# A change to a kernel

A Trainium2 kernel in Tile for eight cores. Each change is traced through the code before it is run; then its result is given, and at the end why.

## The inputs

From the reference program:

~~~python
D_MODEL = 1024
BATCH = 1
SEQ = 1024
DEPTH = 1
D_MIX = D_MODEL
CONV_WIDTH = D_MIX // 2
CONV_K = 3
ATTN_HEADS = 8
HEAD_DIM = 64
ATTN_WIDTH = ATTN_HEADS * HEAD_DIM
IDX_HEADS = 8
IDX_DIM = 64
TOPK_MAX = 256
Q_BLOCK = 128
GROUP_DIM = 64
N_GROUPS = D_MIX // GROUP_DIM
NORM_EPS = 1e-6
NEG_INF = -1e30
IN_SPLIT_SIZES = (CONV_WIDTH, CONV_WIDTH, CONV_WIDTH, CONV_WIDTH,
                  ATTN_WIDTH, ATTN_WIDTH, ATTN_WIDTH, ATTN_WIDTH,
                  IDX_HEADS * IDX_DIM, IDX_DIM, IDX_HEADS)
IN_COLS = sum(IN_SPLIT_SIZES)
kernel_name = "hybrid_shortconv_dsa_alibi_adaln"
_drawn_inputs = setup_float32
def setup_float32(seed: int = 0) -> dict:
    key = jax.random.key(0)
    ks = jax.random.split(key, 12)
    f32 = jnp.float32
    x = jax.random.normal(ks[0], (BATCH, SEQ, D_MODEL), f32)
    c = jax.random.normal(ks[1], (BATCH, D_MODEL), f32)
    w_ada = jax.random.normal(ks[2], (DEPTH, D_MODEL, 3 * D_MODEL), f32) * (0.5 * D_MODEL ** -0.5)
    b_ada = jax.random.normal(ks[3], (DEPTH, 3 * D_MODEL), f32) * 0.02
    w_in = jax.random.normal(ks[4], (DEPTH, D_MODEL, IN_COLS), f32) * (D_MODEL ** -0.5)
    conv_w = jax.random.normal(ks[5], (DEPTH, CONV_K, CONV_WIDTH), f32) * (CONV_K ** -0.5)
    conv_b = jax.random.normal(ks[6], (DEPTH, CONV_WIDTH), f32) * 0.02
    idx_k_gain = 1.0 + 0.02 * jax.random.normal(ks[7], (DEPTH, IDX_DIM), f32)
    idx_k_bias = 0.02 * jax.random.normal(ks[8], (DEPTH, IDX_DIM), f32)
    mix_norm_gain = 1.0 + 0.02 * jax.random.normal(ks[9], (DEPTH, D_MIX), f32)
    w_out = jax.random.normal(ks[10], (DEPTH, D_MIX, D_MODEL), f32) * (D_MIX ** -0.5)
    final_gain = 1.0 + 0.02 * jax.random.normal(ks[11], (D_MODEL,), f32)
    return {"x": x, "c": c, "w_ada": w_ada, "b_ada": b_ada, "w_in": w_in,
            "conv_w": conv_w, "conv_b": conv_b, "idx_k_gain": idx_k_gain,
            "idx_k_bias": idx_k_bias, "mix_norm_gain": mix_norm_gain,
            "w_out": w_out, "final_gain": final_gain}
def setup_float32(seed=0):
    import zlib
    import numpy as np
    out = dict(_drawn_inputs(seed))
    spreads = {}
    factors = {'conv_b': 8.0,
     'idx_k_gain': 4.777,
     'idx_k_bias': 5.523,
     'mix_norm_gain': 8.0,
     'final_gain': 2.824}
    for name, (base, spread) in spreads.items():
        noise = np.random.default_rng([zlib.crc32(name.encode()), seed]).standard_normal(out[name].shape)
        drawn = base * np.exp(spread * noise) if base else spread * noise
        out[name] = __import__('jax').numpy.asarray(drawn.astype(out[name].dtype))
    for name, factor in factors.items():
        out[name] = (out[name] * factor).astype(out[name].dtype)
    return out
def setup_inputs():
    return {k: jnp.asarray(v).astype(jnp.bfloat16) for k, v in setup_float32(0).items()}
~~~

## The kernel

This version passes the check below.

~~~python
from contextlib import ExitStack
import numpy as np
from statistics import NormalDist
import ml_dtypes
from concourse import bass, mybir
from concourse.replica_groups import get_cc_xor_peer_info
A = mybir.AluOpType
F = mybir.ActivationFunctionType
BF = mybir.dt.bfloat16
F32 = mybir.dt.float32
X = mybir.AxisListType.X
SH = ("core_a", "core_b", "hbm")
NB = ml_dtypes.bfloat16
WIN = 24
K = 256
TG = K - WIN / 2 - 0.5
SECANT_AT = (1, 3, 4)
STEPS = [0.9, 0.6, 0.9, 0.5, 0.5]
SLOW, FAST = 0.3, 2.0
NIT = len(STEPS) + 1
def input_shard_spec():
    return {
        "w_ada": (None, None, SH),
        "b_ada": (None, SH),
        "conv_w": (None, None, SH),
        "conv_b": (None, SH),
        "w_out": (None, SH, None),
        "mix_norm_gain": (None, SH),
    }
def _consts():
    i = np.arange(128)
    j, t = i // 16, i % 16
    mats = [np.eye(128, dtype=np.float32)]
    for d in (1, 2):
        same = np.zeros((128, 128), np.float32)
        prev = np.zeros((128, 128), np.float32)
        wrap = np.zeros((128, 128), np.float32)
        for p in range(128):
            if t[p] >= d:
                same[p - d, p] = 1
            else:
                tt = t[p] - d + 16
                prev[16 * j[p] + tt, p] = 1
                if j[p] > 0:
                    wrap[16 * (j[p] - 1) + tt, p] = 1
        mats += [same, prev, wrap]
    mats = np.stack(mats, 1).astype(NB)
    slopes = np.array([2.0 ** -(h + 1) for h in range(8)])
    s = np.arange(1024)
    kaug = np.zeros((4, 8, 1024), np.float32)
    kaug[0] = slopes[:, None] * (s // 8 * 8)
    kaug[1] = slopes[:, None] * (s % 8)
    kaug[2:] = 1.0
    caus = np.zeros((8, 128, 1024), np.float32)
    qaug = np.zeros((8, 4, 8, 128), np.float32)
    NS = 8 + WIN + 1
    scal = np.zeros((8, 128, NS), np.float32)
    for r in range(8):
        q = 128 * j + 16 * r + t
        tie = -(s + 0x1F00).astype(np.uint16).view(NB).astype(np.float32)
        caus[r] = np.where(s[None] <= q[:, None], tie[None], -1e30)
        caus[r, 0:64, 512:] = 0.0
        qaug[r, 0:2] = 1.0
        qaug[r, 2] = -slopes[:, None] * (q // 8 * 8)
        qaug[r, 3] = -slopes[:, None] * (q % 8)
        for p in range(128):
            n = q[p] + 1.0
            z = NormalDist().inv_cdf(1 - TG / n) if n > TG + 1 else -2.2
            z = min(max(z, -2.2), 2.5)
            act = q[p] >= K
            scal[r, p, 0] = z if act else 0.0
            scal[r, p, 1] = 1.0 / (n * NormalDist().pdf(z))
            scal[r, p, 2] = 0.0 if act else -1e20
            scal[r, p, 3] = min(n, K)
            scal[r, p, 8:] = -999.0
            if act:
                scal[r, p, 9:] = K - np.arange(1, WIN + 1) - TG
            else:
                scal[r, p, 8] = n - TG
    return mats, kaug.astype(NB), caus.astype(NB), qaug.astype(NB), scal
def kernel(tc, ins, outs):
    nc = tc.nc
    G = [list(range(8))]
    V, P, C, PE, SY = nc.vector, nc.gpsimd, nc.scalar, nc.tensor, nc.sync
    mats_n, kaug_n, caus_n, qaug_n, scal_n = _consts()
    NS = scal_n.shape[-1]
    mats_d = nc.inline_tensor(mats_n, name="cmats")
    kaug_d = nc.inline_tensor(kaug_n, name="ckaug")
    caus_d = nc.inline_tensor(caus_n, name="ccaus")
    qaug_d = nc.inline_tensor(qaug_n, name="cqaug")
    scal_d = nc.inline_tensor(scal_n, name="cscal")
    x, c, w_ada, b_ada, w_in = ins["x"], ins["c"], ins["w_ada"], ins["b_ada"], ins["w_in"]
    pid = nc.partition_id()
    def after(ins_, dep, sync=True):
        cls = mybir.DependencyClass.Sync if sync else mybir.DependencyClass.NoSync
        tc.add_manual_dep(ins_.ins, dep.ins.name, mybir.DependencyInfo(cls, mybir.DependencyReason.DATA), reason="order")
    with tc.sbuf_pool(name="sb", bufs=1) as sb, tc.sbuf_pool(name="wk", bufs=6) as wk, \
            tc.psum_pool(name="ps", bufs=6) as psp, tc.psum_pool(name="pp", bufs=2) as ppp, \
            ExitStack() as stack, \
            tc.manual_schedule(engines={mybir.EngineType.DVE, mybir.EngineType.Pool, mybir.EngineType.SP, mybir.EngineType.PE, mybir.EngineType.Activation}):
        T = lambda shape, dt, name, tag=None: sb.tile(shape, dt, name=name, tag=tag or name)
        PS = lambda name, shape=[128, 512], dt=F32: psp.tile(shape, dt, name=name, tag="s")
        PO = lambda name, shape=[128, 512], dt=F32: ppp.tile(shape, dt, name=name, tag="o")
        stg = T([11, 128], BF, "stg")
        SY.dma_start(out=stg[0:8], in_=c[0].rearrange("(k p) -> k p", p=128))
        mats = T([128, 7, 128], BF, "mats")
        SY.dma_start(out=mats[:, 0], in_=mats_d[:, 0])
        SY.dma_start(out=stg[8:11], in_=b_ada[0].rearrange("(k p) -> k p", p=128))
        wada = T([128, 8, 384], BF, "wada")
        wav = w_ada[0].rearrange("(k p) n -> p k n", p=128)
        SY.dma_start(out=wada[:, 0:5], in_=wav[:, 0:5])
        SY.dma_start(out=wada[:, 5:8], in_=wav[:, 5:8])
        xo = T([128, 1024], BF, "xo")
        xv = x[0].rearrange("(j r t) d -> j r t d", j=8, r=8)
        SY.dma_start(out=xo[:], in_=xv[:, bass.ds(pid, 1)])
        widx = T([128, 8, 584], BF, "widx")
        wiv = w_in[0].rearrange("(k p) n -> p k n", p=128)[:, :, 4096:4680]
        SY.dma_start(out=widx[:, :, 512:584], in_=wiv[:, :, 512:584])
        SY.dma_start(out=widx[:, 0:4, 0:512], in_=wiv[:, 0:4, 0:512])
        wtail = SY.dma_start(out=widx[:, 4:8, 0:512], in_=wiv[:, 4:8, 0:512])
        stg2 = T([2, 128], BF, "stg2")
        for n, nm in enumerate(("idx_k_gain", "idx_k_bias")):
            SY.dma_start(out=stg2[n:n + 1].rearrange("o (a b) -> o a b", a=2), in_=ins[nm][0:1, :].unsqueeze(1).broadcast_to([1, 2, 64]))
        scal = T([128, NS], F32, "scal")
        SY.dma_start(out=scal[:], in_=scal_d[bass.ds(pid, 1)].rearrange("o p f -> (o p) f"))
        wcol = T([128, 8, 8, 64], BF, "wcol")
        order = [4, 5, 6, 7, 0, 1, 2, 3]
        wv = w_in[0].rearrange("(k p) n -> p k n", p=128)[:, :, 0:4096].rearrange("p k (g r c) -> p k g r c", g=8, r=8)
        def load_w(n):
            return SY.dma_start(out=wcol[:, :, n], in_=wv[:, :, order[n], bass.ds(pid, 1)].rearrange("p k o c -> p k (o c)"))
        load_w(0), load_w(1)
        wo = T([128, 1024], BF, "wo")
        gcv = T([128, 1], BF, "gcv")
        caus = T([128, 1024], BF, "caus")
        SY.dma_start(out=caus[:], in_=caus_d[bass.ds(pid, 1)].rearrange("o p f -> (o p) f"))
        SY.dma_start(out=wo[:], in_=ins["w_out"][0])
        SY.dma_start(out=gcv[:], in_=ins["mix_norm_gain"][0].unsqueeze(1))
        ident = mats[:, 0]
        wrm = T([128, 512], BF, "wrm")
        P.memset(wrm[:], 0.0)
        ones = T([128, 128], BF, "ones")
        P.memset(ones[:], 1.0)
        nhalf = T([128, 8], F32, "nhalf")
        P.memset(nhalf[:], -0.5)
        phalf = T([128, 1], F32, "phalf")
        P.memset(phalf[:], 0.5)
        S = T([128, 1024], F32, "S")
        P.memset(S[0:64, 512:1024], -1e30)
        vst = T([128, 8, 65], BF, "vst")
        P.memset(vst[:, :, 64:65], 1.0)
        tm = T([128, WIN + 1], F32, "tm")
        P.memset(tm[:, 0:1], -1e29)
        Pt = T([128, 8, 8, 128], BF, "Pt")
        oall = [T([128, 7, 512], BF, f"oall{q}") for q in range(2)]
        for o in oall:
            V.memset(o[:], 0.0)
        md = T([128, 8, 3], F32, "md")
        kia = T([128, 8, 2, 128], BF, "kia")
        halls = [T([128, 8, 4, 128], BF, f"hall{q}") for q in range(2)]
        kall = T([68, 8, 1024], BF, "kall")
        qall = T([68, 8, 128], BF, "qall")
        vall = T([128, 8, 8, 65], BF, "vall")
        yrc = T([128, 8, 64], BF, "yrc")
        yra = T([64, 8, 128], BF, "yra")
        wout = T([128, 8, 1024], BF, "wout")
        cc = stack.enter_context(tc.collective(replica_groups=G, sems=10, shared_outs=[
            md[:], kia[:], halls[0][:], halls[1][:], kall[:], qall[:], vall[:], yra[:], yrc[:], wout[:]]))
        nsem = iter(cc.sems)
        def gather(dst, src):
            sem = next(nsem)
            inc = cc.remote_dma_broadcast_einops(dst, src, remote_sem=sem, repeat="R p f -> S p R f")
            return lambda: cc.wait_inc(sem, inc, acquire=[dst])
        def alltoall(dst, src):
            sem = next(nsem)
            inc = cc.remote_dma_broadcast_einops(dst, src, remote_sem=sem, rearrange="R p S f -> S p R f")
            return lambda: cc.wait_inc(sem, inc, acquire=[dst])
        def warm(n, rhs, lhs=None):
            d = PS("wrmp")
            for i in range(n):
                PE.matmul(d[:], ones[:] if lhs is None else lhs, rhs, start=True, stop=True)
        for j in range(1, 8):
            P.memset(Pt[:, j, :, 0:16 * j], 0.0)
        warm(4, wrm[:])
        pt = PS("pt", [128, 11], BF)
        PE.transpose(pt[:], stg[:], ident[0:11, 0:11])
        th8 = T([128, 8], F32, "th8")
        C.activation(out=th8[:], in_=pt[:, 0:8], func=F.Tanh, scale=0.5)
        ca32 = T([128, 8], F32, "ca32")
        V.scalar_tensor_tensor(out=ca32[:], in0=th8[:], scalar=1.0, in1=pt[:, 0:8], op0=A.add, op1=A.mult)
        ca = T([128, 8, 2], BF, "ca")
        V.tensor_copy(out=ca[:, :, 0], in_=ca32[:])
        V.tensor_tensor(out=ca[:, :, 1], in0=ca32[:], in1=ca[:, :, 0], op=A.subtract)
        bT = T([128, 3], F32, "bT")
        V.tensor_copy(out=bT[:], in_=pt[:, 8:11])
        idf = T([128, 128], F32, "idf")
        P.tensor_copy(out=idf[:], in_=ident)
        sq = T([128, 1024], BF, "sq")
        st1 = T([128, 8], F32, "st1")
        C.activation(out=sq[:, 0:512], in_=xo[:, 0:512], func=F.Square, accum_out=st1[:, 0:1])
        V.scalar_tensor_tensor(out=sq[:, 512:1024], in0=xo[:, 512:1024], scalar=1.0, in1=xo[:, 512:1024], op0=A.mult, op1=A.mult, accum_out=st1[:, 6:7])
        warm(4, wrm[:], ident)
        pm = PS("pm", [128, 3, 2])
        for g in range(3):
            for k in range(8):
                PE.matmul(pm[:, g], wada[:, k, 128 * g:128 * g + 128], ca[:, k], start=(k == 0), stop=(k == 7))
        mod = T([128, 3], F32, "mod")
        V.scalar_tensor_tensor(out=bT[:], in0=pm[:, :, 0], scalar=0.5, in1=bT[:], op0=A.mult, op1=A.add)
        modi = V.scalar_tensor_tensor(out=mod[:], in0=pm[:, :, 1], scalar=0.5, in1=bT[:], op0=A.mult, op1=A.add)
        after(wtail, modi)
        gather(md[:], mod[:])()
        mdv = md[:].rearrange("p a b -> p (a b)")
        warm(9, xo[:, 0:512])
        def rstd_of(dst, src, inv_n, w, E=V):
            E.tensor_scalar(out=dst, in0=src, scalar1=inv_n, scalar2=1e-6, op0=A.mult, op1=A.add)
            P.tensor_tensor(out=dst, in0=dst, in1=nhalf[:, 0:w], op=A.pow)
        V.tensor_tensor(out=st1[:, 0:1], in0=st1[:, 0:1], in1=st1[:, 6:7], op=A.add)
        rstd_of(st1[:, 1:2], st1[:, 0:1], 1.0 / 1024, 1)
        rd = T([128, 2, 128], BF, "rd")
        V.tensor_scalar(out=rd[:, 0], in0=ident, scalar1=st1[:, 1:2], scalar2=None, op0=A.mult)
        V.scalar_tensor_tensor(out=rd[:, 1], in0=ident, scalar=st1[:, 1:2], in1=rd[:, 0], op0=A.mult, op1=A.subtract)
        sc1 = T([128, 8], F32, "sc1")
        hhi = T([128, 8, 128], BF, "hhi")
        hlo = T([128, 8, 128], BF, "hlo")
        h32 = T([128, 8, 128], F32, "h32")
        pxs = []
        for kk in range(2):
            for nm in ("pxA", "pxV"):
                px = PS(nm, [128, 4, 128])
                pxs.append(px)
                for k in range(4):
                    for u in range(2):
                        PE.matmul(px[:, k], xo[:, 512 * kk + 128 * k:512 * kk + 128 * k + 128], rd[:, u], start=(u == 0), stop=(u == 1))
        V.tensor_scalar(out=sc1[:], in0=mdv[:, 8:16], scalar1=1.0, scalar2=None, op0=A.add)
        for k in range(8):
            pxA, pxV = pxs[2 * (k // 4)], pxs[2 * (k // 4) + 1]
            C.activation(out=hhi[:, k], in_=pxA[:, k % 4], func=F.Identity, scale=sc1[:, k:k + 1], bias=mdv[:, k:k + 1])
            V.tensor_scalar(out=h32[:, k], in0=pxV[:, k % 4], scalar1=sc1[:, k:k + 1], scalar2=mdv[:, k:k + 1], op0=A.mult, op1=A.add)
            if k % 2:
                (V if k == 7 else P).tensor_tensor(out=hlo[:, k - 1:k + 1], in0=h32[:, k - 1:k + 1], in1=hhi[:, k - 1:k + 1], op=A.subtract)
            if k == 3:
                hw0 = gather(halls[0][:].rearrange("p r k i -> p r (k i)"), hhi[:, 0:4].rearrange("p k i -> p (k i)"))
        pkw = PS("pkw", [128, 72])
        pqi = PS("pqi")
        for k in range(8):
            PE.matmul(pkw[:], hhi[:, k], widx[:, k, 512:584], start=(k == 0), stop=False)
            PE.matmul(pqi[:], hhi[:, k], widx[:, k, 0:512], start=(k == 0), stop=False)
        pt2 = PS("pt2", [128, 2], BF)
        PE.transpose(pt2[:], stg2[:], ident[0:2, 0:2])
        stT = T([128, 2], F32, "stT")
        C.copy(out=stT[:], in_=pt2[:])
        for k in range(8):
            PE.matmul(pkw[:], hlo[:, k], widx[:, k, 512:584], start=False, stop=(k == 7))
        for k in range(8):
            PE.matmul(pqi[:], hlo[:, k], widx[:, k, 0:512], start=False, stop=(k == 7))
        bn = T([128, 6], F32, "bn")
        mvv = T([128, 4], F32, "mvv")
        V.bn_stats(out=bn[:], in_=pkw[:, 0:64])
        V.bn_aggr(out=mvv[:, 0:2], in_=bn[:])
        rstd_of(mvv[:, 2:3], mvv[:, 1:2], 1.0, 1)
        wsg = T([128, 8], F32, "wsg")
        wab = T([128, 8], F32, "wab")
        V.tensor_scalar(out=wsg[:], in0=pkw[:, 64:72], scalar1=0.0, scalar2=2.0, op0=A.is_ge, op1=A.mult)
        V.tensor_scalar(out=wsg[:], in0=wsg[:], scalar1=-1.0, scalar2=None, op0=A.add)
        V.tensor_tensor(out=wab[:], in0=pkw[:, 64:72], in1=wsg[:], op=A.mult)
        kn = T([128, 2, 64], F32, "kn")
        V.tensor_scalar(out=kn[:], in0=pkw[:, 0:64].unsqueeze(1).broadcast_to([128, 2, 64]), scalar1=mvv[:, 0:1], scalar2=mvv[:, 2:3], op0=A.subtract, op1=A.mult)
        pkA = PS("pkA")
        pkV = PS("pkV")
        hown = lambda k: halls[k // 4][:, :, k % 4]
        pqk = [PO("pqk", [128, 4, 128]) for _ in range(2)]
        qkq = [(half, k) for kk in range(2) for half in range(2) for k in range(4 * kk, 4 * kk + 4)]
        def qk_some(n):
            for half, k in qkq[:n]:
                PE.matmul(pqk[half][:], wcol[:, k, 0:2].rearrange("p a b -> p (a b)"), hown(k)[:, 4 * half:4 * half + 4], start=(k == 0), stop=(k == 7))
            del qkq[:n]
        for pk in (pkA, pkV):
            PE.transpose(pk[:, 0:128], kn[:].rearrange("p a b -> p (a b)"), idf[:])
        hw0()
        qk_some(8)
        kim = T([128, 2, 128], BF, "kim")
        k32 = T([128, 128], F32, "k32")
        C.activation(out=kim[:, 0], in_=pkA[:, 0:128], func=F.Identity, scale=stT[:, 0:1], bias=stT[:, 1:2])
        V.tensor_scalar(out=k32[:], in0=pkV[:, 0:128], scalar1=stT[:, 0:1], scalar2=stT[:, 1:2], op0=A.mult, op1=A.add)
        kimi = V.tensor_tensor(out=kim[:, 1], in0=k32[:], in1=kim[:, 0], op=A.subtract)
        kw_ = gather(kia[:].rearrange("p r u i -> p r (u i)"), kim[:].rearrange("p u i -> p (u i)"))
        hw1 = gather(halls[1][:].rearrange("p r k i -> p r (k i)"), hhi[:, 4:8].rearrange("p k i -> p (k i)"))
        kw_()
        hw1()
        lw = load_w(2)
        after(lw, kimi)
        for n in (3, 5, 6, 4, 7):
            load_w(n)
        SY.dma_start(out=mats[:, 1:7], in_=mats_d[:, 1:7])
        cw = T([128, 4, 64], BF, "cw")
        SY.dma_start(out=cw[:, 0:3].rearrange("p a b -> p (a b)"), in_=ins["conv_w"][:].rearrange("o k c -> o (k c)").broadcast_to([128, 192]))
        fg = T([128, 1024], BF, "fg")
        SY.dma_start(out=fg[:], in_=ins["final_gain"][:].unsqueeze(0).broadcast_to([128, 1024]))
        SY.dma_start(out=cw[:, 3], in_=ins["conv_b"][0:1, :].broadcast_to([128, 64]))
        SY.dma_start(out=kall[64:68], in_=kaug_d[:])
        SY.dma_start(out=qall[64:68], in_=qaug_d[bass.ds(pid, 1)].rearrange("o a h i -> (o a) h i"))
        wsp = T([128, 4], F32, "wsp")
        wap = T([128, 4], F32, "wap")
        qi = T([128, 8, 2, 64], BF, "qi")
        pq3 = pqi[:].rearrange("p (h d) -> p h d", h=8)
        C.copy(out=qi[:, :, 0], in_=pq3)
        v42 = lambda ap: ap.rearrange("p (a b) -> p a b", b=2)
        V.tensor_tensor(out=qi[:, :, 1], in0=pq3, in1=qi[:, :, 0], op=A.subtract)
        for dst, src in ((wsp, wsg), (wap, wab)):
            P.tensor_copy(out=dst[64:128], in_=v42(src[64:128])[:, :, 0])
            P.tensor_copy(out=dst[0:64], in_=v42(src[64:128])[:, :, 1])
        gh = T([128, 8], BF, "gh")
        gl = T([128, 8], BF, "gl")
        P.tensor_copy(out=gh[:], in_=mdv[:, 16:24])
        P.tensor_tensor(out=gl[:], in0=mdv[:, 16:24], in1=gh[:], op=A.subtract)
        gd = T([128, 2, 8, 128], BF, "gd")
        for n, g_ in enumerate((gh, gl)):
            P.tensor_tensor(out=gd[:, n], in0=ident.unsqueeze(1).broadcast_to([128, 8, 128]), in1=g_[:].unsqueeze(2).broadcast_to([128, 8, 128]), op=A.mult)
        gcf = T([128, 1], F32, "gcf")
        P.tensor_copy(out=gcf[:], in_=gcv[:])
        gate = T([128, 1024], F32, "gate", "wada")
        wg = T([128, 1024], BF, "wg")
        def fold(half):
            hs = slice(512 * half, 512 * half + 512)
            pg = PS("pg")
            for n in range(2):
                PE.matmul(pg[:], ones[:], gd[:, n, 4 * half:4 * half + 4], start=(n == 0), stop=(n == 1))
            C.activation(out=gate[:, hs], in_=pg[:], func=F.Identity, scale=gcf[:, 0:1])
            P.tensor_tensor(out=wg[:, hs], in0=gate[:, hs], in1=wo[:, hs], op=A.mult)
        pqT = PS("pqT", [128, 8, 128], BF)
        for h in range(8):
            PE.transpose(pqT[:, h], qi[:, h].rearrange("p a b -> p (a b)"), ident)
        qiT = T([128, 8, 128], BF, "qiT")
        qiP = T([128, 4, 2, 64], BF, "qiP")
        V.tensor_copy(out=qiT[:], in_=pqT[:])
        pqT4 = pqT[:].rearrange("p (a b) i -> p a b i", b=2)
        C.copy(out=qiP[:, :, 0], in_=pqT4[:, :, 1, 64:128])
        C.copy(out=qiP[:, :, 1], in_=pqT4[:, :, 0, 64:128])
        Pk = T([128, 512], F32, "Pk")
        acc = T([128, 8], F32, "acc")
        V.memset(acc[:], 0.0)
        kiv = kia[:].rearrange("p r u (j t) -> p u j r t", t=16)
        slo, spk = [caus[:, 0:512]], [caus[:, 512:1024]]
        kT = T([64, 1024], BF, "kT")
        qT = T([64, 8, 128], BF, "qT")
        kTv = kT[:].rearrange("p (j r t) -> p r j t", j=8, r=8)
        def score(q, k4, w, acc_=None):
            ps = PS("ps")
            for u in range(2):
                PE.matmul(ps[:], q, kiv[:, u, k4:k4 + 4], start=(u == 0), stop=(u == 1))
            R = wk.tile([128, 512], F32, name="R")
            C.activation(out=R[:], in_=ps[:], func=F.Relu, scale=w, accum_out=acc_)
            return R
        def add(R, w, dst, src):
            V.scalar_tensor_tensor(out=dst, in0=R[:], scalar=w, in1=src, op0=A.mult, op1=A.add)
        lower = lambda h: score(qiT[:, h], 0, wab[:, h:h + 1], acc[:, h:h + 1])
        packed = lambda p: score(qiP[:, p].rearrange("p a b -> p (a b)"), 4, wap[:, p:p + 1])
        Sl, Su = S[:, 0:512], S[64:128, 512:1024]
        addl = lambda h, R: add(R, wsg[:, h:h + 1], Sl, Sl if h else caus[:, 0:512])
        addp = lambda p, R: add(R, wsp[:, p:p + 1], Pk[:], Pk[:] if p else caus[:, 512:1024])
        sst = T([128, 8], F32, "sst")
        j8 = T([128, 8], F32, "j8")
        XU = T([128, 512], F32, "XU", "h32")
        Sb = T([128, 1024], BF, "Sb")
        t0, zsd, inv, sd2 = sst[:, 0:1], sst[:, 1:2], sst[:, 2:3], sst[:, 3:4]
        for h in range(6):
            addl(h, lower(h))
        R6 = lower(6)
        R7 = lower(7)
        qk_some(2)
        addp(0, packed(0))
        V.scalar_tensor_tensor(out=j8[:], in0=acc[:], scalar=1.0, in1=acc[:], op0=A.mult, op1=A.mult, accum_out=sd2)
        V.scalar_tensor_tensor(out=j8[:], in0=acc[:], scalar=-1.0 / 512, in1=wsg[:], op0=A.mult, op1=A.mult, accum_out=t0)
        V.tensor_scalar(out=sd2, in0=sd2, scalar1=2.141 / 512 ** 2, scalar2=1e-30, op0=A.mult, op1=A.max)
        P.tensor_tensor(out=sd2, in0=sd2, in1=phalf[:], op=A.pow)
        qk_some(2)
        addp(1, packed(1))
        qk_some(2)
        addp(2, packed(2))
        V.tensor_tensor(out=zsd, in0=sd2, in1=scal[:, 0:1], op=A.mult)
        V.scalar_tensor_tensor(out=inv, in0=sd2, scalar=STEPS[0], in1=scal[:, 1:2], op0=A.mult, op1=A.mult)
        qk_some(2)
        addp(3, packed(3))
        C.copy(out=XU[64:128], in_=Pk[0:64])
        V.tensor_tensor(out=t0, in0=t0, in1=zsd, op=A.subtract)
        addl(6, R6)
        V.tensor_tensor(out=Su, in0=Pk[64:128], in1=XU[64:128], op=A.add)
        C.activation(out=Sb[:, 512:1024], in_=S[:, 512:1024], func=F.Identity, bias=t0)
        addl(7, R7)
        V.tensor_scalar(out=Sb[:, 0:512], in0=Sl, scalar1=t0, scalar2=None, op0=A.add)
        tk = T([128, 16], F32, "tk")
        c_ = lambda i: tk[:, i:i + 1]
        t = scal[:, 2:3]
        e, ep, cl, a_, b_, m_ = c_(0), c_(1), c_(2), c_(3), c_(4), c_(5)
        jb = T([128, 1024], BF, "jb")
        for it in range(NIT):
            ec = (e, ep)[it % 2]
            eo = (ep, e)[it % 2]
            V.tensor_scalar(out=jb[:], in0=Sb[:], scalar1=t, scalar2=-TG, op0=A.is_ge, op1=A.add, accum_out=ec)
            if it == NIT - 1:
                break
            m = STEPS[it]
            if it in SECANT_AT:
                V.tensor_scalar(out=a_, in0=ec, scalar1=b_, scalar2=1 - 1 / FAST, op0=A.mult, op1=A.min)
                V.tensor_scalar(out=a_, in0=a_, scalar1=1 - 1 / SLOW, scalar2=-1.0, op0=A.max, op1=A.add)
                V.reciprocal(out=a_, in_=a_)
                V.scalar_tensor_tensor(out=inv, in0=inv, scalar=-m, in1=a_, op0=A.mult, op1=A.mult)
            V.scalar_tensor_tensor(out=c_(7), in0=ec, scalar=inv, in1=t, op0=A.mult, op1=A.add)
            t = c_(7)
            if it + 1 in SECANT_AT:
                V.reciprocal(out=b_, in_=ec)
        tmp = T([128, 1024], F32, "tmp", "widx")
        V.scalar_tensor_tensor(out=tmp[:], in0=jb[:], scalar=-2e30, in1=S[:], op0=A.mult, op1=A.add)
        for w in range(0, WIN, 8):
            V.max(out=tm[:, 1 + w:9 + w], in_=tmp[:])
            if w + 8 < WIN:
                V.match_replace(out=tmp[:], in_to_replace=tm[:, 1 + w:9 + w], in_values=tmp[:], imm_value=-2e30)
        dth = c_(8)
        jt = T([128, WIN + 1], F32, "jt")
        V.scalar_tensor_tensor(out=jt[:], in0=scal[:, 8:NS], scalar=ec, in1=tm[:], op0=A.is_equal, op1=A.mult, accum_out=dth)
        mb = T([128, 1024], BF, "mb")
        for half in range(2):
            V.tensor_scalar(out=mb[:, 512 * half:512 * half + 512], in0=S[:, 512 * half:512 * half + 512], scalar1=dth, scalar2=None, op0=A.is_ge)
        for half in range(2):
            fold(half)
        for half in range(2):
            C.copy(out=kTv[:, 4 * half:4 * half + 4], in_=pqk[half][64:128].rearrange("p r (j t) -> p r j t", t=16))
        gather(kall[0:64], kT[:])()
        for half in range(2):
            C.mul(out=qT[:, 4 * half:4 * half + 4], in_=pqk[half][0:64], mul=0.125)
        alltoall(qall[0:64], qT[:])()
        vT = T([64, 1024], BF, "vT")
        saz = T([64, 8, 128], BF, "saz")
        nat = lambda ap, half: ap.rearrange("p r (j t) -> p j r t", t=16)[:, 4 * half:4 * half + 4]
        for half in range(2):
            pvz = PS("pvz")
            for k in range(8):
                hn = halls[k // 4][:].rearrange("p r k (j t) -> p k j r t", t=16)[:, k % 4, 4 * half:4 * half + 4]
                PE.matmul(pvz[:], wcol[:, k, 2:4].rearrange("p a b -> p (a b)"), hn, start=(k == 0), stop=(k == 7))
            C.copy(out=vT[:, 512 * half:512 * half + 512], in_=pvz[0:64])
            zin = pvz[64:128].rearrange("p (j r t) -> p j r t", r=8, t=16)
            C.activation(out=nat(saz[:], half), in_=zin, func=F.Silu)
        alltoall(yra[:], saz[:])()
        prj = T([128, 8, 4, 64], BF, "prj", "kia")
        def project(r):
            pp = PS("pp", [128, 256])
            for k in range(8):
                PE.matmul(pp[:], hown(k)[:, r], wcol[:, k, 4:8].rearrange("p a b -> p (a b)"), start=(k == 0), stop=(k == 7))
            C.copy(out=prj[:, r].rearrange("p a b -> p (a b)"), in_=pp[:])
        u = T([128, 8, 64], BF, "u")
        uw = T([128, 3, 8, 64], BF, "uw")
        szc = T([128, 8, 64], BF, "szc")
        bch = lambda ap: ap.unsqueeze(1).broadcast_to([128, 2, 64])
        def conv_in(q):
            rr = slice(2 * q, 2 * q + 2)
            C.activation(out=szc[:, rr], in_=prj[:, rr, 3], func=F.Silu)
            P.tensor_tensor(out=u[:, rr], in0=prj[:, rr, 1], in1=prj[:, rr, 2], op=A.mult)
            for n in range(3):
                P.tensor_tensor(out=uw[:, n, rr], in0=u[:, rr], in1=bch(cw[:, n]), op=A.mult)
        def logits(j):
            w = 128 - 16 * j
            for b in range(2):
                lg = PS("lg")
                for h in range(4):
                    PE.matmul(lg[:, h * w:h * w + w], kall[:, 4 * b + h, 128 * j:128 * j + 128], qall[:, 4 * b + h, 16 * j:128], start=True, stop=True)
                C.activation(out=Pt[:, j, 4 * b:4 * b + 4, 16 * j:128], in_=lg[:, 0:4 * w].rearrange("p (h w) -> p h w", h=4), func=F.Exp)
        project(0)
        pv = PS("pv", [128, 8, 64], BF)
        for j in range(8):
            PE.transpose(pv[:, j], vT[:, 128 * j:128 * j + 128], ident[0:64, 0:64])
        C.copy(out=vst[:, :, 0:64], in_=pv[:])
        gather(vall[:].rearrange("p h j d -> p h (j d)"), vst[:].rearrange("p j d -> p (j d)"))()
        gather(wout[:], wg[:])()
        for r in range(1, 8):
            project(r)
            if r % 2:
                conv_in(r // 2)
        for j in range(5):
            logits(j)
        pc = PS("pc", [128, 8, 64])
        PE.matmul(pc[:], ident, uw[:, 2], start=True, stop=False)
        PE.matmul(pc[:], ident, cw[:, 3].unsqueeze(1).broadcast_to([128, 8, 64]), start=False, stop=False)
        for dlt in (1, 2):
            b0 = 1 + 3 * (dlt - 1)
            PE.matmul(pc[:], mats[:, b0], uw[:, 2 - dlt], start=False, stop=False)
            PE.matmul(pc[:, 1:8], mats[:, b0 + 1], uw[:, 2 - dlt, 0:7], start=False, stop=False)
            PE.matmul(pc[:, 0:1], mats[:, b0 + 2], uw[:, 2 - dlt, 7:8], start=False, stop=(dlt == 2))
        for j in range(5, 8):
            logits(j)
        mT = T([128, 8, 128], BF, "mT")
        for half in range(2):
            pmT = PS("pmT", [128, 4, 128], BF)
            for j in range(4):
                PE.transpose(pmT[:, j], mb[:, 512 * half + 128 * j:512 * half + 128 * j + 128], ident)
            if half == 0:
                C.copy(out=mT[:, 0:4], in_=pmT[:])
            else:
                V.tensor_copy(out=mT[:, 4:8], in_=pmT[:])
        pcs = T([128, 8, 64], F32, "pcs", "Pk")
        C.copy(out=pcs[:], in_=pc[:])
        lnj = T([128, 1], F32, "lnj")
        C.activation(out=lnj[:], in_=phalf[:], func=F.Sqrt)
        epsb = T([128, 1], F32, "epsb")
        P.memset(epsb[:], 1e-6)
        yc = T([128, 8, 64], F32, "yc")
        yq = T([128, 8, 64], F32, "yq", "caus")
        gs = T([128, 8], F32, "gs")
        P.tensor_tensor(out=yc[:], in0=pcs[:], in1=prj[:, :, 0], op=A.mult)
        for g in range(8):
            C.activation(out=yq[:, g], in_=yc[:, g], func=F.Square, accum_out=gs[:, g:g + 1])
        C.activation(out=gs[:], in_=gs[:], func=F.Sqrt, scale=1.0 / 64, bias=epsb[:])
        ys = T([128, 8, 64], F32, "ys", "tmp2")
        P.tensor_tensor(out=ys[:], in0=yc[:], in1=szc[:], op=A.mult)
        pcnt = PS("pcnt", [128, 32])
        for j in range(8):
            PE.matmul(pcnt[:, 0:1], mT[:, j], ones[:, 0:1], start=(j == 0), stop=(j == 7))
        chk = T([128, 17], BF, "chk")
        po = [PO("po", [128, 4, 65]) for _ in range(2)]
        for b in range(2):
            PE.matmul(po[b][:].rearrange("p a b -> p (a b)"), ones[:], wrm[:, 0:260], start=True, stop=False)
        o2 = T([128, 8, 64], F32, "o2")
        sm = T([128, 8], F32, "sm")
        go = T([128, 8], F32, "go")
        y2 = T([128, 8, 64], BF, "y2")
        for j in range(8):
            V.tensor_tensor(out=Pt[:, j, :, 16 * j:128], in0=Pt[:, j, :, 16 * j:128], in1=mT[:, j, 16 * j:128].unsqueeze(1).broadcast_to([128, 8, 128 - 16 * j]), op=A.mult)
            for h in range(8):
                PE.matmul(po[h // 4][:, h % 4], Pt[:, j, h], vall[:, h, j], start=False, stop=(j == 7 and h % 4 == 3))
            if j == 4:
                V.reciprocal(out=gs[:], in_=gs[:])
                P.tensor_tensor(out=szc[:], in0=ys[:], in1=gs[:].unsqueeze(2).broadcast_to([128, 8, 64]), op=A.mult)
                alltoall(yrc[:], szc[:])()
                stack.close()
                c2 = stack.enter_context(tc.collective(replica_groups=G, sems=2, shared_outs=[o[:] for o in oall]))
        C.activation(out=o2[:, 0:4], in_=po[0][:, :, 0:64], func=F.Square)
        C.activation(out=o2[:, 4:8], in_=po[1][:, :, 0:64], func=F.Square)
        for b in range(2):
            V.tensor_copy(out=sm[:, 4 * b:4 * b + 4], in_=po[b][:, :, 64])
        P.tensor_scalar(out=chk[:, 0:8], in0=sm[:], scalar1=1e-15, scalar2=None, op0=A.is_ge)
        sm2 = T([128, 8], F32, "sm2")
        V.scalar_tensor_tensor(out=sm2[:], in0=sm[:], scalar=64e-6, in1=sm[:], op0=A.mult, op1=A.mult)
        V.tensor_reduce(out=go[:], in_=o2[:], axis=X, op=A.add)
        V.tensor_tensor(out=go[:], in0=go[:], in1=sm2[:], op=A.add)
        P.tensor_scalar(out=chk[:, 8:16], in0=go[:], scalar1=1e37, scalar2=None, op0=A.is_le)
        gr = T([128, 8], F32, "gr")
        C.activation(out=gr[:], in_=go[:], func=F.Sqrt, scale=1.0 / 64)
        V.reciprocal(out=gr[:], in_=gr[:])
        yT = T([128, 8, 128], BF, "yT")
        def new_pw():
            pw = [PS("pw") for _ in range(2)]
            for half in range(2):
                PE.matmul(pw[half][:], ident, xo[:, 512 * half:512 * half + 512], start=True, stop=False)
            return pw
        def proj(pw, ks, half):
            for k in ks:
                PE.matmul(pw[half][:], yT[:, k], wout[:, k, 512 * half:512 * half + 512], start=False, stop=(k == ks[-1]))
        def attn_t(b, y2):
            pya = PS("pya", [128, 2, 128], BF)
            for k in range(2):
                PE.transpose(pya[:, k], y2[:, 4 * b + 2 * k:4 * b + 2 * k + 2].rearrange("p a b -> p (a b)"), ident)
            return pya
        def attn_gate(b, pya):
            yv = yra[:, 4 * b:4 * b + 4].rearrange("p (k u) i -> p u k i", u=2)
            for uu in range(2):
                V.tensor_tensor(out=yT[64 * uu:64 * uu + 64, 4 + 2 * b:6 + 2 * b], in0=pya[64 * uu:64 * uu + 64], in1=yv[:, uu], op=A.mult)
        om = [T([128, 512], BF, f"om{q}") for q in range(2)]
        def finish(pw):
            for half in range(2):
                C.activation(out=sq[:, 512 * half:512 * half + 512], in_=pw[half][:], func=F.Square, accum_out=st1[:, 2 + half:3 + half])
                if half == 0:
                    V.tensor_scalar(out=st1[:, 4:5], in0=st1[:, 2:3], scalar1=1.0 / 1024, scalar2=1e-6, op0=A.mult, op1=A.add)
            C.activation(out=st1[:, 5:6], in_=st1[:, 3:4], func=F.Sqrt, scale=1.0 / 1024, bias=st1[:, 4:5])
            V.reciprocal(out=st1[:, 5:6], in_=st1[:, 5:6])
            for q in range(2):
                V.scalar_tensor_tensor(out=om[q][:], in0=pw[q][:], scalar=st1[:, 5:6], in1=fg[:, 512 * q:512 * q + 512], op0=A.mult, op1=A.mult)
        pw = new_pw()
        pyas = []
        for b in range(2):
            V.tensor_tensor(out=y2[:, 4 * b:4 * b + 4], in0=po[b][:, :, 0:64], in1=gr[:, 4 * b:4 * b + 4].unsqueeze(2).broadcast_to([128, 4, 64]), op=A.mult)
            pyas.append(attn_t(b, y2))
        pyc = PS("pyc", [128, 4, 128], BF)
        for k in range(4):
            PE.transpose(pyc[:, k], yrc[:, 2 * k:2 * k + 2].rearrange("p a b -> p (a b)"), ident)
        C.copy(out=yT[:, 0:4], in_=pyc[:])
        for b in range(2):
            attn_gate(b, pyas[b])
        V.tensor_tensor(out=chk[:, 16:17], in0=pcnt[:, 0:1], in1=scal[:, 3:4], op=A.is_equal)
        pck = PS("pck", [128, 17])
        PE.matmul(pck[:], ones[:], chk[:], start=True, stop=True)
        for half in range(2):
            proj(pw, (4, 5, 6, 7, 0, 1, 2, 3), half)
        bad = T([128, 17], F32, "bad")
        nbad = T([128, 1], F32, "nbad")
        V.tensor_scalar(out=bad[:], in0=pck[:], scalar1=127.5, scalar2=0.0, op0=A.is_lt, op1=A.add, accum_out=nbad[:])
        flag = T([1, 1], mybir.dt.int32, "flag")
        V.tensor_copy(out=flag[:], in_=nbad[0:1])
        finish(pw)
        redo = nc.values_load(flag[:], engines=[mybir.EngineType.DVE, mybir.EngineType.Activation, mybir.EngineType.PE], min_val=0, max_val=17)
        def slow():
            W = T([128, 2, 1024], F32, "W", "hall0")
            D = T([128, 2, 1024], F32, "D", "hall1")
            m8 = T([128, 8], F32, "m8")
            V.tensor_copy(out=W[:, 0], in_=S[:])
            for _ in range(K // 8):
                V.max(out=m8[:], in_=W[:, 0])
                V.match_replace(out=W[:, 0], in_to_replace=m8[:], in_values=W[:, 0], imm_value=-3e38)
            V.tensor_scalar(out=W[:, 0], in0=W[:, 0], scalar1=-2e38, scalar2=None, op0=A.is_lt)
            V.scalar_tensor_tensor(out=W[:, 0], in0=S[:], scalar=-1e29, in1=W[:, 0], op0=A.is_gt, op1=A.mult)
            V.tensor_scalar(out=W[:, 0], in0=W[:, 0], scalar1=-1.0, scalar2=1e30, op0=A.add, op1=A.mult)
            mxx = T([128, 8], F32, "mxx")
            ssum = T([128, 8], F32, "ssum")
            po2 = PS("po2", [128, 8, 64])
            Ptv = Pt[:].rearrange("p a b c -> p (a b c)")
            for h in range(8):
                L = (W[:, 1], D[:, h % 2])[h % 3 != 0]
                for half in range(2):
                    pl = PS("pl")
                    hs = slice(512 * half, 512 * half + 512)
                    PE.matmul(pl[:], qall[:, h], kall[:, h, hs], start=True, stop=True)
                    V.tensor_tensor(out=L[:, hs], in0=pl[:], in1=W[:, 0, hs], op=A.add)
                V.tensor_reduce(out=mxx[:, h:h + 1], in_=L, axis=X, op=A.max)
                V.tensor_scalar(out=mxx[:, h:h + 1], in0=mxx[:, h:h + 1], scalar1=-1.0, scalar2=None, op0=A.mult)
                o_ = 2048 * (h % 4)
                Pm, PTt = Ptv[:, o_:o_ + 1024], Ptv[:, o_ + 1024:o_ + 2048]
                C.activation(out=Pm, in_=L, func=F.Exp, bias=mxx[:, h:h + 1], accum_out=ssum[:, h:h + 1])
                pT = PS("pT", [128, 8, 128], BF)
                for j in range(8):
                    PE.transpose(pT[:, j], Pm[:, 128 * j:128 * j + 128], ident)
                C.copy(out=PTt, in_=pT[:].rearrange("p a b -> p (a b)"))
                for j in range(8):
                    PE.matmul(po2[:, h], PTt[:, 128 * j:128 * j + 128], vall[:, h, j, 0:64], start=(j == 0), stop=(j == 7))
            V.reciprocal(out=ssum[:], in_=ssum[:])
            V.tensor_tensor(out=o2[:], in0=po2[:], in1=ssum[:].unsqueeze(2).broadcast_to([128, 8, 64]), op=A.mult)
            V.tensor_tensor(out=yc[:], in0=o2[:], in1=o2[:], op=A.mult)
            V.tensor_reduce(out=go[:], in_=yc[:], axis=X, op=A.add)
            C.activation(out=gr[:], in_=go[:], func=F.Sqrt, scale=1.0 / 64, bias=epsb[:])
            V.reciprocal(out=gr[:], in_=gr[:])
            V.tensor_tensor(out=y2[:], in0=o2[:], in1=gr[:].unsqueeze(2).broadcast_to([128, 8, 64]), op=A.mult)
            for b in range(2):
                attn_gate(b, attn_t(b, y2))
            pw2 = new_pw()
            for half in range(2):
                proj(pw2, range(8), half)
            finish(pw2)
        with tc.If(redo != 0):
            slow()
        for arm in tc.SwitchCoreId([mybir.EngineType.Pool]):
            rank = arm.logical % 8
            base = arm.logical - rank
            if rank:
                peer = get_cc_xor_peer_info(arm.logical, rank, node_id_4=arm.node_id_4)
                for q in range(2):
                    c2.remote_dma(oall[q][:, rank - 1], om[q][:], remote_sem=c2.sems[q], pid=peer.peer_pid,
                                  routing_id=peer.peer_routing_id, dma_engine_mask=peer.peer_dma_mask)
            else:
                total = sum(bin(get_cc_xor_peer_info(base + r, r, node_id_4=arm.node_id_4).peer_dma_mask).count("1") for r in range(1, 8))
                c2.wait_entry_barrier(synchronizes=[o[:] for o in oall])
                for q in range(2):
                    c2.wait_inc(c2.sems[q], total, acquire=[oall[q][:]])
        stack.close()
        ov = outs[0][0].rearrange("(j r t) d -> j t r d", j=8, r=8)
        for q in range(2):
            SY.dma_start(out=ov[:, :, 0, 512 * q:512 * q + 512], in_=om[q][:])
        for q in range(2):
            for j in range(8):
                SY.dma_start(out=ov[j][:, 1:8, 512 * q:512 * q + 512], in_=oall[q][16 * j:16 * j + 16])
~~~

## The check

Each version is built for the chip and then run in the instruction-level simulator with its race detector on. The run must end, and the outputs must be finite and agree with the reference within bounds. A version can fail by a data race, a semaphore race, a deadlock, NaN or inf, wrong values, a read of memory that it has not written, or a refusal by the build. The simulator fills memory that was never written with NaN and refuses most reads of bytes that still belong to an earlier tile. Tile gives a tile its slot at its first write; tiles of one tag take their slots in the order in which the code first writes them, while other ready work may be reordered; a deadlock over slots is found when the kernel is built.

## Change 1, to the kernel above

~~~diff
--- before.py
+++ after.py
@@ -14,9 +14,9 @@
 WIN = 24
 K = 256
 TG = K - WIN / 2 - 0.5
-SECANT_AT = (1, 3, 4)
-STEPS = [0.9, 0.6, 0.9, 0.5, 0.5]
-SLOW, FAST = 0.3, 2.0
+SECANT_AT = (1, 2, 3)
+STEPS = [0.8, 0.9, 0.7, 0.6, 0.7]
+SLOW, FAST = 0.2, 2.0
 NIT = len(STEPS) + 1
 def input_shard_spec():
     return {
@@ -72,6 +72,7 @@
             scal[r, p, 1] = 1.0 / (n * NormalDist().pdf(z))
             scal[r, p, 2] = 0.0 if act else -1e20
             scal[r, p, 3] = min(n, K)
+            scal[r, p, 4] = 5.142 / 512 ** 2 * (z * z - 1) / 6 if act else 0.0
             scal[r, p, 8:] = -999.0
             if act:
                 scal[r, p, 9:] = K - np.arange(1, WIN + 1) - TG
@@ -362,31 +363,41 @@
         XU = T([128, 512], F32, "XU", "h32")
         Sb = T([128, 1024], BF, "Sb")
         t0, zsd, inv, sd2 = sst[:, 0:1], sst[:, 1:2], sst[:, 2:3], sst[:, 3:4]
-        for h in range(6):
-            addl(h, lower(h))
-        R6 = lower(6)
-        R7 = lower(7)
-        qk_some(2)
-        addp(0, packed(0))
+        Rl, Rp = [], []
+        for p in range(4):
+            Rl.append(lower(p))
+            addl(p, Rl[p])
+            Rp.append(packed(p))
+            addp(p, Rp[p])
+        for h in range(4, 8):
+            Rl.append(lower(h))
+        qk_some(8)
+        C.copy(out=XU[64:128], in_=Pk[0:64])
+        addl(4, Rl[4])
+        addl(5, Rl[5])
+        V.tensor_tensor(out=Su, in0=Pk[64:128], in1=XU[64:128], op=A.add)
+        k3, rv = sst[:, 4:5], sst[:, 5:6]
+        j9 = T([128, 8], F32, "j9")
         V.scalar_tensor_tensor(out=j8[:], in0=acc[:], scalar=1.0, in1=acc[:], op0=A.mult, op1=A.mult, accum_out=sd2)
-        V.scalar_tensor_tensor(out=j8[:], in0=acc[:], scalar=-1.0 / 512, in1=wsg[:], op0=A.mult, op1=A.mult, accum_out=t0)
+        V.scalar_tensor_tensor(out=j9[:], in0=acc[:], scalar=-1.0 / 512, in1=wsg[:], op0=A.mult, op1=A.mult, accum_out=t0)
         V.tensor_scalar(out=sd2, in0=sd2, scalar1=2.141 / 512 ** 2, scalar2=1e-30, op0=A.mult, op1=A.max)
-        P.tensor_tensor(out=sd2, in0=sd2, in1=phalf[:], op=A.pow)
-        qk_some(2)
-        addp(1, packed(1))
-        qk_some(2)
-        addp(2, packed(2))
-        V.tensor_tensor(out=zsd, in0=sd2, in1=scal[:, 0:1], op=A.mult)
-        V.scalar_tensor_tensor(out=inv, in0=sd2, scalar=STEPS[0], in1=scal[:, 1:2], op0=A.mult, op1=A.mult)
-        qk_some(2)
-        addp(3, packed(3))
-        C.copy(out=XU[64:128], in_=Pk[0:64])
+        P.tensor_tensor(out=zsd, in0=sd2, in1=phalf[:], op=A.pow)
+        V.scalar_tensor_tensor(out=j8[:], in0=j8[:], scalar=1.0, in1=j9[:], op0=A.mult, op1=A.mult, accum_out=k3)
+        V.reciprocal(out=rv, in_=sd2)
+        V.tensor_tensor(out=k3, in0=k3, in1=rv, op=A.mult)
+        addl(6, Rl[6])
+        V.scalar_tensor_tensor(out=t0, in0=k3, scalar=scal[:, 4:5], in1=t0, op0=A.mult, op1=A.add)
+        V.scalar_tensor_tensor(out=inv, in0=zsd, scalar=STEPS[0], in1=scal[:, 1:2], op0=A.mult, op1=A.mult)
+        V.tensor_tensor(out=zsd, in0=zsd, in1=scal[:, 0:1], op=A.mult)
         V.tensor_tensor(out=t0, in0=t0, in1=zsd, op=A.subtract)
-        addl(6, R6)
-        V.tensor_tensor(out=Su, in0=Pk[64:128], in1=XU[64:128], op=A.add)
+        addl(7, Rl[7])
+        V.tensor_scalar(out=Sb[:, 0:512], in0=Sl, scalar1=t0, scalar2=None, op0=A.add)
+        for half in range(2):
+            C.copy(out=kTv[:, 4 * half:4 * half + 4], in_=pqk[half][64:128].rearrange("p r (j t) -> p r j t", t=16))
+        gather(kall[0:64], kT[:])()
+        for half in range(2):
+            fold(half)
         C.activation(out=Sb[:, 512:1024], in_=S[:, 512:1024], func=F.Identity, bias=t0)
-        addl(7, R7)
-        V.tensor_scalar(out=Sb[:, 0:512], in0=Sl, scalar1=t0, scalar2=None, op0=A.add)
         tk = T([128, 16], F32, "tk")
         c_ = lambda i: tk[:, i:i + 1]
         t = scal[:, 2:3]
@@ -421,15 +432,11 @@
         for half in range(2):
             V.tensor_scalar(out=mb[:, 512 * half:512 * half + 512], in0=S[:, 512 * half:512 * half + 512], scalar1=dth, scalar2=None, op0=A.is_ge)
         for half in range(2):
-            fold(half)
-        for half in range(2):
-            C.copy(out=kTv[:, 4 * half:4 * half + 4], in_=pqk[half][64:128].rearrange("p r (j t) -> p r j t", t=16))
-        gather(kall[0:64], kT[:])()
-        for half in range(2):
             C.mul(out=qT[:, 4 * half:4 * half + 4], in_=pqk[half][0:64], mul=0.125)
         alltoall(qall[0:64], qT[:])()
         vT = T([64, 1024], BF, "vT")
         saz = T([64, 8, 128], BF, "saz")
+        pvzs = []
         nat = lambda ap, half: ap.rearrange("p r (j t) -> p j r t", t=16)[:, 4 * half:4 * half + 4]
         for half in range(2):
             pvz = PS("pvz")
@@ -437,7 +444,9 @@
                 hn = halls[k // 4][:].rearrange("p r k (j t) -> p k j r t", t=16)[:, k % 4, 4 * half:4 * half + 4]
                 PE.matmul(pvz[:], wcol[:, k, 2:4].rearrange("p a b -> p (a b)"), hn, start=(k == 0), stop=(k == 7))
             C.copy(out=vT[:, 512 * half:512 * half + 512], in_=pvz[0:64])
-            zin = pvz[64:128].rearrange("p (j r t) -> p j r t", r=8, t=16)
+            pvzs.append(pvz)
+        for half in range(2):
+            zin = pvzs[half][64:128].rearrange("p (j r t) -> p j r t", r=8, t=16)
             C.activation(out=nat(saz[:], half), in_=zin, func=F.Silu)
         alltoall(yra[:], saz[:])()
         prj = T([128, 8, 4, 64], BF, "prj", "kia")
@@ -464,17 +473,19 @@
                     PE.matmul(lg[:, h * w:h * w + w], kall[:, 4 * b + h, 128 * j:128 * j + 128], qall[:, 4 * b + h, 16 * j:128], start=True, stop=True)
                 C.activation(out=Pt[:, j, 4 * b:4 * b + 4, 16 * j:128], in_=lg[:, 0:4 * w].rearrange("p (h w) -> p h w", h=4), func=F.Exp)
         project(0)
+        project(1)
         pv = PS("pv", [128, 8, 64], BF)
         for j in range(8):
             PE.transpose(pv[:, j], vT[:, 128 * j:128 * j + 128], ident[0:64, 0:64])
         C.copy(out=vst[:, :, 0:64], in_=pv[:])
         gather(vall[:].rearrange("p h j d -> p h (j d)"), vst[:].rearrange("p j d -> p (j d)"))()
         gather(wout[:], wg[:])()
-        for r in range(1, 8):
+        conv_in(0)
+        for r in range(2, 8):
             project(r)
             if r % 2:
                 conv_in(r // 2)
-        for j in range(5):
+        for j in range(8):
             logits(j)
         pc = PS("pc", [128, 8, 64])
         PE.matmul(pc[:], ident, uw[:, 2], start=True, stop=False)
@@ -484,8 +495,6 @@
             PE.matmul(pc[:], mats[:, b0], uw[:, 2 - dlt], start=False, stop=False)
             PE.matmul(pc[:, 1:8], mats[:, b0 + 1], uw[:, 2 - dlt, 0:7], start=False, stop=False)
             PE.matmul(pc[:, 0:1], mats[:, b0 + 2], uw[:, 2 - dlt, 7:8], start=False, stop=(dlt == 2))
-        for j in range(5, 8):
-            logits(j)
         mT = T([128, 8, 128], BF, "mT")
         for half in range(2):
             pmT = PS("pmT", [128, 4, 128], BF)
@@ -535,12 +544,12 @@
         C.activation(out=o2[:, 4:8], in_=po[1][:, :, 0:64], func=F.Square)
         for b in range(2):
             V.tensor_copy(out=sm[:, 4 * b:4 * b + 4], in_=po[b][:, :, 64])
-        P.tensor_scalar(out=chk[:, 0:8], in0=sm[:], scalar1=1e-15, scalar2=None, op0=A.is_ge)
+        V.tensor_scalar(out=chk[:, 0:8], in0=sm[:], scalar1=1e-15, scalar2=None, op0=A.is_ge)
+        V.tensor_tensor(out=chk[:, 16:17], in0=pcnt[:, 0:1], in1=scal[:, 3:4], op=A.is_equal)
         sm2 = T([128, 8], F32, "sm2")
         V.scalar_tensor_tensor(out=sm2[:], in0=sm[:], scalar=64e-6, in1=sm[:], op0=A.mult, op1=A.mult)
         V.tensor_reduce(out=go[:], in_=o2[:], axis=X, op=A.add)
         V.tensor_tensor(out=go[:], in0=go[:], in1=sm2[:], op=A.add)
-        P.tensor_scalar(out=chk[:, 8:16], in0=go[:], scalar1=1e37, scalar2=None, op0=A.is_le)
         gr = T([128, 8], F32, "gr")
         C.activation(out=gr[:], in_=go[:], func=F.Sqrt, scale=1.0 / 64)
         V.reciprocal(out=gr[:], in_=gr[:])
@@ -550,9 +559,9 @@
             for half in range(2):
                 PE.matmul(pw[half][:], ident, xo[:, 512 * half:512 * half + 512], start=True, stop=False)
             return pw
-        def proj(pw, ks, half):
+        def proj(pw, ks, half, last):
             for k in ks:
-                PE.matmul(pw[half][:], yT[:, k], wout[:, k, 512 * half:512 * half + 512], start=False, stop=(k == ks[-1]))
+                PE.matmul(pw[half][:], yT[:, k], wout[:, k, 512 * half:512 * half + 512], start=False, stop=(last and k == ks[-1]))
         def attn_t(b, y2):
             pya = PS("pya", [128, 2, 128], BF)
             for k in range(2):
@@ -572,29 +581,29 @@
             V.reciprocal(out=st1[:, 5:6], in_=st1[:, 5:6])
             for q in range(2):
                 V.scalar_tensor_tensor(out=om[q][:], in0=pw[q][:], scalar=st1[:, 5:6], in1=fg[:, 512 * q:512 * q + 512], op0=A.mult, op1=A.mult)
-        pw = new_pw()
+        P0 = [mybir.EngineType.DVE, mybir.EngineType.Activation, mybir.EngineType.PE]
+        V.tensor_scalar(out=chk[:, 8:16], in0=go[:], scalar1=1e37, scalar2=None, op0=A.is_le)
+        pck = PS("pck", [128, 17])
+        PE.matmul(pck[:], ones[:], chk[:], start=True, stop=True)
         pyas = []
         for b in range(2):
             V.tensor_tensor(out=y2[:, 4 * b:4 * b + 4], in0=po[b][:, :, 0:64], in1=gr[:, 4 * b:4 * b + 4].unsqueeze(2).broadcast_to([128, 4, 64]), op=A.mult)
             pyas.append(attn_t(b, y2))
+        bad = T([128, 17], F32, "bad")
+        nbad = T([128, 1], F32, "nbad")
+        V.tensor_scalar(out=bad[:], in0=pck[:], scalar1=127.5, scalar2=0.0, op0=A.is_lt, op1=A.add, accum_out=nbad[:])
+        flag = T([1, 1], mybir.dt.int32, "flag")
+        V.tensor_copy(out=flag[:], in_=nbad[0:1])
+        pw = new_pw()
         pyc = PS("pyc", [128, 4, 128], BF)
         for k in range(4):
             PE.transpose(pyc[:, k], yrc[:, 2 * k:2 * k + 2].rearrange("p a b -> p (a b)"), ident)
         C.copy(out=yT[:, 0:4], in_=pyc[:])
         for b in range(2):
             attn_gate(b, pyas[b])
-        V.tensor_tensor(out=chk[:, 16:17], in0=pcnt[:, 0:1], in1=scal[:, 3:4], op=A.is_equal)
-        pck = PS("pck", [128, 17])
-        PE.matmul(pck[:], ones[:], chk[:], start=True, stop=True)
-        for half in range(2):
-            proj(pw, (4, 5, 6, 7, 0, 1, 2, 3), half)
-        bad = T([128, 17], F32, "bad")
-        nbad = T([128, 1], F32, "nbad")
-        V.tensor_scalar(out=bad[:], in0=pck[:], scalar1=127.5, scalar2=0.0, op0=A.is_lt, op1=A.add, accum_out=nbad[:])
-        flag = T([1, 1], mybir.dt.int32, "flag")
-        V.tensor_copy(out=flag[:], in_=nbad[0:1])
-        finish(pw)
-        redo = nc.values_load(flag[:], engines=[mybir.EngineType.DVE, mybir.EngineType.Activation, mybir.EngineType.PE], min_val=0, max_val=17)
+        for half in range(2):
+            proj(pw, (0, 1, 2, 3), half, False)
+        redo = nc.values_load(flag[:], engines=P0, min_val=0, max_val=17)
         def slow():
             W = T([128, 2, 1024], F32, "W", "hall0")
             D = T([128, 2, 1024], F32, "D", "hall1")
@@ -637,12 +646,11 @@
             V.tensor_tensor(out=y2[:], in0=o2[:], in1=gr[:].unsqueeze(2).broadcast_to([128, 8, 64]), op=A.mult)
             for b in range(2):
                 attn_gate(b, attn_t(b, y2))
-            pw2 = new_pw()
-            for half in range(2):
-                proj(pw2, range(8), half)
-            finish(pw2)
         with tc.If(redo != 0):
             slow()
+        for half in range(2):
+            proj(pw, (4, 5, 6, 7), half, True)
+        finish(pw)
         for arm in tc.SwitchCoreId([mybir.EngineType.Pool]):
             rank = arm.logical % 8
             base = arm.logical - rank
~~~

### Trace

1. The diff in order.
 - Constants: `SECANT_AT`, `STEPS`, `SLOW`, and new column `scal[r, p, 4]`.
 - Score section: tag `R` of `wk` (6 slots), PSUM tag `s` (6), `qk_some`, `XU`, `Pk`, `sst` columns 4 and 5, new `j9`; the `kall` gather and `fold` move ahead of the search.
 - V projection: two `pvz` tiles kept in `pvzs`.
 - `project(1)` moves ahead of the `pv` transposes and `conv_in(0)` out of the loop; all `logits` go before `pc`.
 - Tail: `chk` columns 0:8 and 8:16 move from Pool to DVE and column 16 moves earlier; `pck`, `bad`, `flag` move up; `proj` splits around `tc.If`; `finish` runs once; `slow` loses `pw2`.

2. Constants. NS = 8 + 24 + 1 = 33, so column 4 exists. The later `scal[r, p, 8:]` fill does not touch it, and columns 0 to 3 keep their users. Inactive rows get 0.0 there.

3. Secant state: does any trip read `b_` unwritten? Trip 0: `it + 1` = 1 is in the tuple, so `b_` = 1/ec is written. Trip 1 reads it and rewrites it for 2, trip 2 for 3, and trip 3 reads it and writes none. Trip 4 uses the plain step, and trip 5 breaks after counting. The count is an integer and TG = 243.5, so `ec` is never 0. For an inactive row ec·b_ = 1, min gives 0.5, max with -4 leaves 0.5, and add gives -0.5, so the reciprocal is finite. `inv` stays bounded, and t stays near -1e20, between the scores and -1e30. A row missing the 24-wide window leaves `dth` at 0, which `chk[:, 16:17]` normally sees, so a slower search costs time through `slow`.

4. `R` slots: 12 tiles are written in the order l0, p0, l1, p1, l2, p2, l3, p3, l4, l5, l6, l7. l3 (seventh) needs the release of l0 by `addl(0)`, and l7 (twelfth) that of p2 by `addp(2)`. DVE reaches `addp(3)` before needing l4, so nothing DVE waits for stands behind a slot it must free itself. At most l4 to l7 plus two older ones are live.

5. ScalarE against DVE: can the `XU` copy and `Su` block each other? ScalarE runs Relu l4 to l7, then `C.copy(out=XU[64:128], in_=Pk[0:64])`, which waits for `addp(3)`, already ahead on DVE. DVE runs `addl(4)`, `addl(5)`, `Su`. No cycle. `Su` reads `Pk[64:128]` and `XU[64:128]`, both starting at partition 64.

6. `qkq` holds 2·2·4 = 16 entries. The first `qk_some(8)` takes kk = 0 and the new one takes kk = 1, k = 4 to 7 for both halves, where `stop` falls at k = 7. The old four calls of 2 also made 8. `halls[1]` was acquired by `hw1()`, and the two `pqk` tiles lie in separate banks.

7. Statistics: all eight `lower` calls precede the reads of `acc`, so every column is accumulated. `j8` = acc², `j9` = -acc·wsg/512, and the third product writes `j8` in place elementwise, summing into `k3`. Both operands are float32. `sd2` is at least 1e-30, so `rv` is at most 1e30 and no division by zero occurs. Pool reads `sd2` for the pow while DVE reads it for `rv`: two reads. Pool writes `zsd`, and DVE reads it for `inv` before overwriting it, a tracked dependency. Sign: `k3` carries -Σ s·acc³/512, and column 4 carries 5.142/512²·(z²-1)/6, giving minus the skew term in `t0`, which itself is minus the mean. The signs agree.

8. `Sl` receives heads 0 to 7 in order on DVE, `Sb[:, 0:512]` is formed after `addl(7)`, and ScalarE forms the other half with the final `t0`. Both precede the first `jb` by data dependencies.

9. Moved gather: does a semaphore change its role? `nsem` hands out md, hall0, kia, hall1, kall, qall, yra, vall, wout, yrc: ten, matching `sems=10`, in the old order. Every core sends `kall` before waiting. Pool work after that wait begins with the `wg` product; the pow DVE needs comes earlier. `kT` is written by two copies after `qk_some(8)`. No cycle.

10. `fold`: `gd`, `gcf`, `wo`, `ones` are written or loaded earlier. `gate` takes the `wada` slot: 4096 bytes in one of 6144, and the last `wada` read is the `pm` matmul. `wg` is complete before `gather(wout[:], wg[:])`.

11. `pvzs`: two `s` banks stay live until the Silu calls, with ScalarE reading both and PE writing nothing further to them. `project(1)` fills `prj[:, 1]` before `conv_in(0)`. The loop runs 2 to 7 and calls `conv_in(1)`, `(2)`, `(3)`, so all four pairs are covered before `pc`.

12. `logits` 0 to 7 before `pc`: they need only `kall`, `qall` and `Pt`, all acquired. `pc` waits for `uw` from Pool, which waits for nothing from `pc`.

13. Tail checks. `chk` columns 0:8, 16 and 8:16 are all written by DVE before the `pck` matmul. The Trainium skill's PSUM page bars GpSimd from PSUM and allows a VectorE instruction at most one PSUM tensor input; the `chk[:, 16:17]` line uses DVE with `pcnt` in PSUM and `scal` in SBUF, which fits. `pck` sums over 128 rows, and `bad`, `nbad`, `flag` follow before `values_load`.

14. PSUM slots: `pck`, two `pya`, two `pw`, `pyc` are 6 even if none were released, and `pcnt` is released by the `chk` read. In `slow`, `pw` holds 2 and `po2` 1, leaving 3 for `pl`, `pT` and `pya`. The passing `slow` kept `po2` through 24 later allocations, so slots come from a free pool and not a strict ring.

15. Does the `pw` sum survive the branch? `new_pw` starts with ident (start=True), then k = 0 to 3 with stop False, then k = 4 to 7 with stop at 7. The skill says `first_mm` clears bits only in its own bank; matmuls in `slow` use other banks because `pw` is still live, so the bits of `pw` stay set.

16. Does a taken branch give the right result? The early `proj` reads only `yT[:, 0:4]`. `slow` rewrites `yT[:, 4:8]` through `attn_gate`, and the following `proj` reads those, so stale attention is never added. `finish(pw)` then writes `om` once, before the remote DMAs. The branch contains no collective, so cores may differ.

17. Space: `j9` adds 32 bytes per partition, and `pw2` had been PSUM under the same tag. Growth is negligible.

18. Weighing: no certain fault was found. The riskiest access is the accumulation of `pw` across `tc.If`; it is closed by `proj(pw, (4, 5, 6, 7), half, True)` reading `yT` after the branch while both banks remain allocated. The remaining doubt is the retuned search, and the count check backs it. The forecast is a pass.

Verdict before the run: it passes the check (chance of passing: 83 in 100).

### Result

The version deadlocked.

~~~text
concourse.bass_interp.DeadlockException: Deadlock detected!
Tile pl_1123 (needed by I-1048, BassTileConditionalBlock from kernel.py::649) is waiting for a slot of tag 's' of pool 'ps' (bufs=6); only 2 of that tag's slots are held (by pw_1014, pw_1015), but this control-flow block can't start until as many are free as its body uses.
If the tiles on a line above must be live at the same time, raise bufs= for their tag or give some of them another tag.
Core 0, ins I-1356, InstMatmult from kernel.py::564 deadlocked waiting for instruction I-1349, InstTensorTensor from kernel.py::573 to complete in instruction I-1356
Core 0, ins I-1356, InstMatmult from kernel.py::564 deadlocked waiting for instruction I-1350, InstTensorTensor from kernel.py::573 to complete in instruction I-1356
Core 0, ins I-1356, InstMatmult from kernel.py::564 deadlocked waiting for instruction I-1048, BassTileConditionalBlock from kernel.py::649 to start in instruction I-1356
Core 0, ins I-1357, InstMatmult from kernel.py::564 deadlocked waiting for instruction I-1356, InstMatmult from kernel.py::564 to start in instruction I-1357
Core 0, ins I-1358, InstMatmult from kernel.py::564 deadlocked waiting for instruction I-1357, InstMatmult from kernel.py::564 to start in instruction I-1358
Core 0, ins I-1359, InstMatmult from kernel.py::564 deadlocked wait
~~~

## Trying a fix

The message says that the `tc.If` block waits for slots of tag `s` for `pl_1123`; `pw_1014` and `pw_1015` hold 2 of 6, and the block starts only when as many are free as its body uses. Four remain. `slow` writes `po2`, sixteen `pl`, eight `pT` and two `pya`, so its demand is likely all 6. Step 14 counted only simultaneous live tiles. The change put the last uses of `pw`, `proj(pw, (4, 5, 6, 7), half, True)` and `finish(pw)`, behind the block: the block waits for `pw`, whose release waits for the block. The last message line is cut. The sums need banks outside tag `s`. Tag `o` has two, its `po` tiles end with the `y2` products before `new_pw()`, and `slow` uses none. This keeps the split projection and adds no bank.

~~~diff
--- before.py
+++ after.py
@@ -556,5 +556,5 @@
         yT = T([128, 8, 128], BF, "yT")
         def new_pw():
-            pw = [PS("pw") for _ in range(2)]
+            pw = [PO("pw") for _ in range(2)]
             for half in range(2):
                 PE.matmul(pw[half][:], ident, xo[:, 512 * half:512 * half + 512], start=True, stop=False)
~~~

With `pw` in tag `o`, all 6 slots of `s` can be free once `pck`, both `pya` and `pyc` are read. PSUM stays at 6 + 2 = 8 banks. The identity matmuls now wait for the `y2` products, which need nothing from `pw`, so no cycle appears. Each `pw` begins with `start=True`, which clears the old bits of its bank. What remains is a fault the deadlock hid, in the retuned search or in the values across the branch. Chance of passing: 88 in 100.

The patched version passed the check.

The pass bears out that `pw` in tag `s` blocked the branch, and the patch cures that. It does not show how many slots the block asks for, and the patched version was not run on a chip. "The sums need banks outside tag `s`" is too strong: `new_pw()` and both `proj` calls could stand after the branch, without the early projection. The patch makes the first `pw` matmuls wait for the `po` readers.

## Why change 1 failed

The deciding rule comes from the message: a control-flow block is admitted as a whole, and not tile by tile; as the message puts it, this block can't start until as many slots of tag `s` are free as its body uses. The run with `pw` in tag `o` agrees with it.

In the kernel before change 1, `finish(pw)` stood above `with tc.If(redo != 0):`, so the first `pw` pair could be released without the branch, and `pw2` was created and finished inside it.

On a chip. The build stops while the instructions are being ordered, so no program exists and nothing reaches a chip.

The trace in hindsight. Step 14 went wrong: "In `slow`, `pw` holds 2 and `po2` 1, leaving 3 for `pl`, `pT` and `pya`." It assumed, unchecked, that it is enough for slots inside the block to be granted one tile at a time as they free up, as outside it. The comparison with the passing `slow` missed that no `pw` was live across the branch there. Listing the `s` tiles live at the branch beside those the body creates would have shown the conflict to a reader who knows that a block is admitted whole.

Step 18 named the right access, `pw` across `tc.If`, but closed it with "both banks remain allocated", which is the very condition that blocks the branch. Step 15 used the same fact to settle the values only.

Step 9 speaks of "Pool work after that wait". `cc.wait_inc` by default executes nothing and holds no engine, so that ordering argument was unnecessary; its conclusion stands.

To carry over. When a change keeps a tile live across a `tc.If`, compare the tag's free slots at the block with what the whole body uses of that tag, and check whether the tile's release depends on the block itself.
